# Transformer block with dilated attention and a convolved gated feed-forward network

A Trainium2 kernel in Tile, and a series of changes to it. Each change is traced through the code, then its result is given.

The kernel normalises `x`, keeps its transpose as the high and low parts `hh` and `hl`, and runs 48 attention blocks (six units of eight) that project, normalise, score and attend on PE, ACT, DVE and Pool. A list `plan` gives every stage a time; the stages are traced in sorted order, and `manual_schedule` keeps that order on the four engines, while DMAs issued from `nc.sync` may move. `second_phase` closes the weight pool `pw` and opens `pb` for the output projection and the residual tiles `x1`; a second norm then refills `hh` and `hl`. The feed-forward part interleaves `up` and `down` tasks, with `fetch` splitting weights ahead of their use. Tile orders engines by the tiles they touch, and a tag's `bufs` slots pass on when the last reader of a tile is done.

## The inputs

The reference program's inputs, by name, type and shape:

~~~text
x: float32 [1, 1024, 1024]
mixer_norm: float32 [1, 1024]
ffn_norm: float32 [1, 1024]
attn_w_in: float32 [1, 1024, 4608]
attn_q_gain: float32 [1, 3, 64]
attn_k_gain: float32 [1, 3, 64]
attn_w_out: float32 [1, 512, 1024]
conv_w_in: float32 [0, 1024, 2048]
conv_b_in: float32 [0, 2048]
conv_dw_w: float32 [0, 31, 1024]
conv_dw_b: float32 [0, 1024]
conv_ln_g: float32 [0, 1024]
conv_ln_b: float32 [0, 1024]
conv_w_out: float32 [0, 1024, 1024]
conv_b_out: float32 [0, 1024]
hgrn_w_in: float32 [0, 1024, 4096]
hgrn_lb_logits: float32 [1, 1024]
hgrn_norm_g: float32 [0, 1024]
hgrn_w_out: float32 [0, 1024, 1024]
ffn_w_up: float32 [1, 1024, 5632]
ffn_conv_w: float32 [1, 3, 5632]
ffn_conv_b: float32 [1, 5632]
ffn_w_down: float32 [1, 2816, 1024]
~~~

## The kernel

This version passes the check below.

~~~python
from contextlib import ExitStack
import concourse.bass as bass
import concourse.tile as tile
from concourse import mybir
from concourse.masks import make_identity
from concourse._compat import with_exitstack
F32 = mybir.dt.float32
F32R = mybir.dt.float32r
I32 = mybir.dt.int32
AF = mybir.ActivationFunctionType
ALU = mybir.AluOpType
AX = mybir.AxisListType
PSUM = bass.MemoryType.PSUM
DRAM = bass.MemoryType.DRAM
P = 128
S = 1024
D = 1024
KT = D // P
NH = 8
DH = 64
GW = NH * DH
DIL = (1, 4, 16)
F = 2816
NF = F // P
EPS = 1e-6
NEG = -1e30
WA = 12
WB = 12
LA = 2
T0 = 4
T = [-.55, 1.1, 1.2, 2.7, 3.05, 5.05, 6.5, 7.5, 7.6, 8.5, 9.5, 8.6]
@with_exitstack
def trunk(ctx: ExitStack, tc: tile.TileContext, x, mixer_norm, ffn_norm, w_in, q_gain, k_gain,
          w_out, w_up, conv_w, conv_b, w_down, out):
    nc = tc.nc
    const = ctx.enter_context(tc.tile_pool(name="const", bufs=1))
    hh = const.tile([P, KT, S], F32R, name="hh")
    hl = const.tile([P, KT, S], F32R, name="hl")
    ident = const.tile([P, P], F32, name="ident")
    make_identity(nc, ident)
    gbc = const.tile([P, D], F32, name="gbc")
    half = const.tile([P, 8], F32, name="half")
    nc.gpsimd.memset(half, -0.5)
    mask = const.tile([P, 2, P], F32, name="mask")
    nc.gpsimd.memset(mask, 0.0)
    nc.gpsimd.affine_select(out=mask[:, 0], in_=mask[:, 0], compare_op=ALU.is_ge, fill=NEG, base=0,
                            pattern=[[1, P]], channel_multiplier=-1)
    nc.gpsimd.affine_select(out=mask[:, 1], in_=mask[:, 1], compare_op=ALU.is_ge, fill=NEG, base=0,
                            pattern=[[-1, P]], channel_multiplier=1)
    mask2 = const.tile([P, P], F32, name="mask2")
    par = const.tile([P, P], I32, name="par")
    nc.gpsimd.iota(par, pattern=[[1, P]], base=0, channel_multiplier=1)
    nc.vector.tensor_scalar(par, par, 1, None, op0=ALU.bitwise_and)
    nc.vector.tensor_scalar(mask2, par, NEG, None, op0=ALU.mult)
    nc.gpsimd.affine_select(out=mask2, in_=mask2, compare_op=ALU.is_ge, fill=NEG, base=0,
                            pattern=[[-1, P]], channel_multiplier=1)
    gains = const.tile([P, 6], F32, name="gains")
    cw = const.tile([P, 4, 2 * NF], F32, name="cw")
    grow = const.tile([6, P], F32, name="grow")
    dram = ctx.enter_context(tc.tile_pool(name="dram", bufs=1, space=DRAM))
    ud = {(g, hf): dram.tile([S, 264], F32, name=f"ud{g}{hf}") for g in range(3) for hf in range(2)}
    od = dram.tile([S, GW], F32, name="od")
    small = ctx.enter_context(tc.tile_pool(name="small", bufs=4))
    def rstd(ss, n, count):
        t = small.tile([P, 8], F32, name="ms")
        r = small.tile([P, 8], F32, name="rs")
        nc.gpsimd.tensor_scalar(t[:, :n], ss, 1.0 / count, EPS, op0=ALU.mult, op1=ALU.add)
        nc.gpsimd.tensor_tensor(r[:, :n], t[:, :n], half[:, :n], op=ALU.pow)
        return r[:, :n]
    nc.sync.dma_start(gbc, mixer_norm.to_broadcast([P, D]))
    pw = tc.tile_pool(name="pw", bufs=1, side="left", reuse_waits="tile")
    AW = pw.__enter__()
    pa = tc.tile_pool(name="pa", bufs=1, side="right", reuse_waits="tile")
    A = pa.__enter__()
    ppa = tc.tile_pool(name="ppa", bufs=1, space=PSUM, reuse_waits="tile")
    PA = ppa.__enter__()
    class Normed:
        def __init__(self, i, xt):
            self.i, self.xt = i, xt
            self.n = A.tile([P, D], F32, name="xn", tag="sm", bufs=2)
            ss = small.tile([P, 1], F32, name="ss1")
            nc.scalar.activation(self.n, xt, AF.Square, accum_out=ss)
            self.r = rstd(ss, 1, D)
        def scale(self):
            nc.vector.scalar_tensor_tensor(self.n, self.xt, self.r, gbc, op0=ALU.mult, op1=ALU.mult)
        def turn(self, q):
            pt = PA.tile([P, 4, P], F32, name="xT", tag="s", bufs=2)
            for j in range(4):
                kt = 4 * q + j
                nc.tensor.transpose(pt[:, j], self.n[:, kt * P:(kt + 1) * P], ident)
            dst = (slice(None), slice(4 * q, 4 * q + 4), slice(self.i * P, (self.i + 1) * P))
            nc.scalar.copy(hh[dst], pt)
            nc.vector.tensor_sub(hl[dst], pt, hh[dst].bitcast(F32))
    for t in range(2):
        nc.sync.dma_start(grow[0:3, t * DH:(t + 1) * DH], q_gain)
        nc.sync.dma_start(grow[3:6, t * DH:(t + 1) * DH], k_gain)
    def toks(g, t, c):
        if g == 0:
            return t[..., c * P:(c + 1) * P]
        if g == 1:
            r, b = divmod(c, 2)
            return t[..., b * 512 + r:(b + 1) * 512:4]
        return t[..., c::8]
    def rows(g, t, c):
        if g == 0:
            return t[c * P:(c + 1) * P, :]
        if g == 1:
            r, b = divmod(c, 2)
            return t[b * 512:(b + 1) * 512, :].rearrange("(n r) c -> r n c", r=4)[r]
        return t.rearrange("(n r) c -> r n c", r=8)[c]
    units = [(0, 0), (1, 0), (2, 0), (1, 1), (2, 1), (0, 1)]
    last = {2: 0, 5: 1}
    Ws = {}
    def load_x(i):
        xt = A.tile([P, D], F32, name="xt", tag="pt", bufs=2)
        nc.sync.dma_start(xt, x[i * P:(i + 1) * P, :])
        return xt
    def load_w(u, kt):
        g, hf = units[u]
        raw = AW.tile([P, 3, 256], F32, name="raw", bufs=3)
        src = w_in[kt * P:(kt + 1) * P, g * 3 * GW:(g + 1) * 3 * GW]
        nc.sync.dma_start(raw, src.rearrange("p (t c) -> p t c", t=3)[:, :, hf * 256:(hf + 1) * 256])
        w = AW.tile([P, 2, 768], F32R, name="w", bufs=WA)
        rv = raw.rearrange("p t c -> p (t c)")
        nc.scalar.copy(w[:, 0], rv)
        (nc.vector if kt % 2 else nc.gpsimd).tensor_sub(w[:, 1], rv, w[:, 0].bitcast(F32))
        Ws[u, kt] = w
    class Block:
        def __init__(self, u, n):
            self.u = u
            self.g, self.hf = units[u]
            self.c = n
            self.has_prev = n > 0 if self.g == 0 else self.g == 1 and n % 2 == 1
            self.prev = None
            self.pT = {}
        def project(self, k):
            if k == 0:
                self.qk = PA.tile([P, 512], F32, name="qk", bufs=2)
            if k == 2:
                self.vp = PA.tile([P, 256], F32, name="vp", bufs=1)
            if k < KT:
                a, b = toks(self.g, hh[:, k], self.c), toks(self.g, hl[:, k], self.c)
                w = Ws[self.u, k]
                nc.tensor.matmul(self.qk, a, w[:, 0, :512], start=k == 0, stop=False)
                nc.tensor.matmul(self.qk, a, w[:, 1, :512], start=False, stop=False)
                nc.tensor.matmul(self.qk, b, w[:, 0, :512], start=False, stop=k == KT - 1)
            k -= 2
            if k >= 0:
                a, b = toks(self.g, hh[:, k], self.c), toks(self.g, hl[:, k], self.c)
                w = Ws[self.u, k]
                nc.tensor.matmul(self.vp, a, w[:, 0, 512:], start=k == 0, stop=False)
                nc.tensor.matmul(self.vp, a, w[:, 1, 512:], start=False, stop=False)
                nc.tensor.matmul(self.vp, b, w[:, 0, 512:], start=False, stop=k == KT - 1)
        def norm(self):
            sq = A.tile([P, 512], F32, name="sq", bufs=1)
            nc.scalar.activation(sq, self.qk, AF.Square)
            ss = small.tile([P, 8], F32, name="ss8")
            nc.vector.tensor_reduce(ss, sq.rearrange("p (h d) -> p h d", d=DH), axis=AX.X, op=ALU.add)
            self.r = rstd(ss, 8, DH)
        def scale(self):
            self.qn = A.tile([P, 8, DH], F32, name="qn", bufs=2)
            nc.vector.tensor_tensor(self.qn, self.qk.rearrange("p (h d) -> p h d", d=DH),
                                    self.r[:, :, None].to_broadcast([P, 8, DH]), op=ALU.mult)
        def values(self):
            self.v = v = A.tile([P, 4, 2, DH], F32R, name="v", bufs=4)
            vv = self.vp.rearrange("p (h d) -> p h d", h=4)
            nc.scalar.copy(v[:, :, 0], vv)
            nc.vector.tensor_sub(v[:, :, 1], vv, v[:, :, 0].bitcast(F32))
        def kept(self):
            self.kT = kT = A.tile([P, 2, 2, 2 * P], F32R, name="kT", bufs=3)
            if self.has_prev:
                for z in range(2):
                    nc.gpsimd.tensor_copy(kT[:, z, :, :P], self.prev.kT[:, z, :, P:])
        def heads_T(self):
            g = self.g
            tr = PA.tile([P, 4, P], F32, name="tr", tag="tr", bufs=2)
            for j in range(4):
                nc.tensor.transpose(tr[:, j], self.qn[:, 2 * j:2 * j + 2], ident)
            self.qT = qT = A.tile([P, 2, 2, P], F32R, name="qT", bufs=2)
            kT = self.kT
            gq, gk = gains[:, g:g + 1], gains[:, 3 + g:4 + g]
            nc.scalar.activation(qT[:, 0], tr[:, 0:2], AF.Copy, scale=gq)
            nc.vector.scalar_tensor_tensor(qT[:, 1], tr[:, 0:2], gq, qT[:, 0].bitcast(F32),
                                           op0=ALU.mult, op1=ALU.subtract)
            kc = kT[:, :, :, P:]
            nc.scalar.activation(kc[:, 0], tr[:, 2:4], AF.Copy, scale=gk)
            nc.vector.scalar_tensor_tensor(kc[:, 1], tr[:, 2:4], gk, kc[:, 0].bitcast(F32),
                                           op0=ALU.mult, op1=ALU.subtract)
        def scores(self):
            g, hf, c = self.g, self.hf, self.c
            self.lo = lo = 0 if self.has_prev else P
            self.nk = 2 if self.has_prev else 1
            sc = [PA.tile([P, 2, 2 * P], F32, name=f"s{e}", tag="s", bufs=2) for e in range(2)]
            for p in range(2):
                for n, (zq, zk) in enumerate(((0, 0), (0, 1), (1, 0))):
                    for e in range(2):
                        hd = slice(e * DH, (e + 1) * DH)
                        nc.tensor.matmul(sc[e][:, p, lo:], self.qT[hd, zq, p], self.kT[hd, zk, p, lo:],
                                         start=n == 0, stop=n == 2)
            if self.u not in last:
                st = A.tile([P, 264], F32, name="ust", bufs=3)
            else:
                self.mt = A.tile([P, 3, 264], F32, name="mt", bufs=2)
                for z, gg in enumerate([gg for gg in range(3) if gg != g]):
                    nc.sync.dma_start(self.mt[:, z], rows(g, ud[gg, hf], c))
                st = self.mt[:, 2]
            self.st = st
            self.sm = sm = A.tile([P, 4, 2 * P], F32, name="sm", tag="sm", bufs=2)
            m = mask.rearrange("p a b -> p (a b)")[:, lo:] if g < 2 else mask2
            for h in range(4):
                p, e = divmod(h, 2)
                nc.vector.tensor_tensor_reduce(
                    out=sm[:, h, lo:], in0=sc[e][:, p, lo:], in1=m, op0=ALU.add, op1=ALU.min,
                    scale=-1.0, scalar=3e38, accum_out=st[:, 256 + h:257 + h])
                nc.scalar.activation(sm[:, h, lo:], sm[:, h, lo:], AF.Exp, scale=-1.0,
                                     bias=st[:, 256 + h:257 + h], accum_out=st[:, 260 + h:261 + h])
        def weights_T(self, p):
            lo, nk = self.lo, self.nk
            pt = PA.tile([P, 2, nk, P], F32, name="pt", tag="tr", bufs=2)
            for e in range(2):
                for j in range(nk):
                    nc.tensor.transpose(pt[:, e, j], self.sm[:, 2 * p + e, lo + j * P:lo + (j + 1) * P],
                                        ident)
            self.pT[p] = pT = A.tile([P, 2, 2, nk, P], F32R, name="pT", tag="pt", bufs=2)
            nc.scalar.copy(pT[:, 0], pt)
            nc.vector.tensor_sub(pT[:, 1], pt, pT[:, 0].bitcast(F32))
        def attend(self, p):
            g, hf, c = self.g, self.hf, self.c
            nk, pT, st = self.nk, self.pT[p], self.st
            vs = (self.prev.v, self.v) if self.has_prev else (self.v,)
            if p == 0:
                self.uo = PA.tile([P, 4, 2, DH], F32, name="u", bufs=1)
            uo = self.uo
            for e in range(2):
                h = 2 * p + e
                for j in range(nk):
                    nc.tensor.matmul(uo[:, h], pT[:, 0, e, j], vs[j][:, h],
                                     start=j == 0, stop=False)
                    nc.tensor.matmul(uo[:, h, 0], pT[:, 1, e, j], vs[j][:, h, 0],
                                     start=False, stop=j == nk - 1)
            if p == 0:
                return
            nc.vector.tensor_reduce(st[:, 0:256].rearrange("p (h d) -> p h d", h=4),
                                    uo.rearrange("p h z d -> p h d z"), axis=AX.X, op=ALU.add)
            if self.u in last:
                self.merge()
            else:
                nc.sync.dma_start(rows(g, ud[g, hf], c), st)
        def merge_weights(self):
            if self.u not in last:
                return
            mt = self.mt
            nm = small.tile([P, 4], F32, name="nm")
            neg, sums = mt[:, :, 256:260], mt[:, :, 260:264]
            nc.vector.tensor_reduce(nm, neg.rearrange("p g h -> p h g"), axis=AX.X, op=ALU.min)
            e = small.tile([P, 3, 4], F32, name="e")
            nc.vector.tensor_tensor(e, nm[:, None, :].to_broadcast([P, 3, 4]), neg, op=ALU.subtract)
            nc.scalar.activation(e, e, AF.Exp)
            z3 = small.tile([P, 3, 4], F32, name="z3")
            nc.gpsimd.tensor_tensor(z3, e, sums, op=ALU.mult)
            z = small.tile([P, 4], F32, name="z")
            nc.gpsimd.tensor_add(z, z3[:, 0], z3[:, 1])
            nc.gpsimd.tensor_add(z, z, z3[:, 2])
            self.e, self.z = e, z
        def merge_others(self):
            if self.u not in last:
                return
            mt = self.mt
            rz = small.tile([P, 4], F32, name="rz")
            nc.vector.reciprocal(rz, self.z)
            self.f = f = small.tile([P, 3, 4], F32, name="f")
            nc.gpsimd.tensor_tensor(f, self.e, rz[:, None, :].to_broadcast([P, 3, 4]), op=ALU.mult)
            self.o3 = o3 = A.tile([P, 2, 4, DH], F32, name="o3", bufs=1)
            for gg in range(2):
                nc.gpsimd.tensor_tensor(o3[:, gg], mt[:, gg, 0:256].rearrange("p (h d) -> p h d", h=4),
                                        f[:, gg, :, None].to_broadcast([P, 4, DH]), op=ALU.mult)
            nc.gpsimd.tensor_add(o3[:, 0], o3[:, 0], o3[:, 1])
        def merge(self):
            hf = self.hf
            o = A.tile([P, 4, DH], F32, name="o", bufs=2)
            nc.vector.tensor_tensor(o, self.st[:, 0:256].rearrange("p (h d) -> p h d", h=4),
                                    self.f[:, 2, :, None].to_broadcast([P, 4, DH]), op=ALU.mult)
            nc.gpsimd.tensor_add(o, o, self.o3[:, 0])
            self.o = o.rearrange("p h d -> p (h d)")
            if self is not blocks[-1]:
                nc.sync.dma_start(rows(self.g, od, self.c)[:, hf * 256:(hf + 1) * 256], self.o)
    plan = []
    def at(t, f, *args):
        plan.append((t, len(plan), f, args))
    xs = {}
    def get_x(i):
        xs[i] = load_x(i)
    def first(i):
        xs[i] = Normed(i, xs[i])
    def tp_gains():
        tp = PA.tile([P, 512], F32, name="tp", tag="tr", bufs=2)
        nc.tensor.transpose(tp[:, :6], grow, ident[:6, :6])
        nc.vector.tensor_scalar(gains[:, 0:3], tp[:, 0:3], DH ** -0.5, None, op0=ALU.mult)
        nc.vector.tensor_copy(gains[:, 3:6], tp[:, 3:6])
    blocks = [Block(u, n) for u in range(6) for n in range(8)]
    for i in range(8):
        at(8 * i - 9, get_x, i)
        at(8 * i - 8.5, first, i)
        at(8 * i - 3.6, lambda i: xs[i].scale(), i)
        at(8 * i - 3.5, lambda i: xs[i].turn(0), i)
        at(8 * i - 3.4, lambda i: xs[i].turn(1), i)
    at(-1, tp_gains)
    SP = WA - KT
    for u in range(6):
        for kt in range(KT):
            if u == 0:
                at(-4 + kt * 0.1, load_w, u, kt)
            elif kt < SP:
                at(64 * u - 32 + 4 * kt, load_w, u, kt)
            else:
                at(64 * u - KT + (kt - SP) + 2 + .9, load_w, u, kt)
    for i, b in enumerate(blocks):
        b.prev = blocks[i - 1] if b.has_prev else None
        for k in range(KT + 2):
            at(8 * i + k, b.project, k)
        e = 8 * i + 8
        at(e + T[0], b.norm)
        at(e + T[1], b.values)
        at(e + T[2], b.kept)
        at(e + T[3], b.scale)
        at(e + T[4], b.heads_T)
        at(e + T[5], b.scores)
        at(e + T[6], b.weights_T, 0)
        at(e + T[7], b.weights_T, 1)
        at(e + T[8], b.merge_weights)
        at(e + T[9], b.attend, 0)
        at(e + T[10], b.attend, 1)
        at(e + T[11], b.merge_others)
    Bs = {}
    wo = {}
    N = 8 * len(blocks)
    def second_phase():
        nonlocal pw
        pw.__exit__(None, None, None)
        pw = tc.tile_pool(name="pb", bufs=1, side="left", reuse_waits="tile")
        Bs["B"] = B = pw.__enter__()
        nc.sync.dma_start(gbc, ffn_norm.to_broadcast([P, D]))
        for kt in range(4):
            wo[kt] = split(w_out[kt * P:(kt + 1) * P, :], [P, D])
        Bs["x1"] = [B.tile([P, D], F32, name=f"x1_{i}", tag="x1", bufs=8) for i in range(8)]
        for i in range(8):
            nc.sync.dma_start(Bs["x1"][i], x[i * P:(i + 1) * P, :])
    nsplit = [0]
    def split(src, shape):
        B = Bs["B"]
        raw = B.tile(shape, F32, name="wraw", bufs=2)
        nc.sync.dma_start(raw, src)
        h = B.tile(shape, F32R, name="wh", tag="w", bufs=WB)
        l = B.tile(shape, F32R, name="wl", tag="w", bufs=WB)
        nc.scalar.copy(h, raw)
        nsplit[0] += 1
        (nc.vector if nsplit[0] in (2, 4) else nc.gpsimd).tensor_sub(l, raw, h.bitcast(F32))
        return h, l
    ols, oTs, ys, n2 = {}, {}, {}, {}
    def load_o(i):
        ol = A.tile([P, GW], F32, name="ol", tag="qn", bufs=2)
        w = GW if i < 7 else 256
        nc.sync.dma_start(ol[:, :w], od[i * P:(i + 1) * P, :w])
        ols[i] = ol
    def turn_o(i):
        tr = PA.tile([P, 4, P], F32, name="otr", tag="tr", bufs=2)
        for j in range(4):
            src = blocks[-1].o[:, (j - 2) * P:(j - 1) * P] if i == 7 and j > 1 else ols[i][:, j * P:(j + 1) * P]
            nc.tensor.transpose(tr[:, j], src, ident)
        oTs[i] = oT = A.tile([P, 2, 4, P], F32R, name="oT", tag="pt", bufs=2)
        nc.scalar.copy(oT[:, 0], tr)
        nc.vector.tensor_sub(oT[:, 1], tr, oT[:, 0].bitcast(F32))
    def out_project(i, hf):
        y = PA.tile([P, 512], F32, name="y", tag="qk", bufs=2)
        oT = oTs[i]
        cs = slice(hf * 512, (hf + 1) * 512)
        for kt in range(4):
            wh, wl = wo[kt]
            nc.tensor.matmul(y, oT[:, 0, kt], wh[:, cs], start=kt == 0, stop=False)
            nc.tensor.matmul(y, oT[:, 0, kt], wl[:, cs], start=False, stop=False)
            nc.tensor.matmul(y, oT[:, 1, kt], wh[:, cs], start=False, stop=kt == 3)
        x1 = Bs["x1"][i]
        nc.vector.tensor_add(x1[:, cs], x1[:, cs], y)
    at(N + 1.05, second_phase)
    for i in range(8):
        t = N + T0 + 6 * i
        at(t - 6.5, load_o, i)
        at(t - 1.2, turn_o, i)
        at(t, out_project, i, 0)
        at(t + 3, out_project, i, 1)
        at(t + 3.1, lambda i: n2.update({i: Normed(i, Bs["x1"][i])}), i)
        at(t + 6.4, lambda i: n2[i].scale(), i)
        at(t + 8.5, lambda i: n2[i].turn(0), i)
        at(t + 8.6, lambda i: n2[i].turn(1), i)
    ET = mybir.EngineType
    ctx.enter_context(tc.manual_schedule(engines={ET.PE, ET.Activation, ET.DVE, ET.Pool}))
    for _, _, f, args in sorted(plan, key=lambda x: x[:2]):
        f(*args)
    ppa.__exit__(None, None, None)
    pa.__exit__(None, None, None)
    B, x1 = Bs["B"], Bs["x1"]
    pc = tc.tile_pool(name="pc", bufs=1, side="right", reuse_waits="tile")
    E = pc.__enter__()
    ppb = tc.tile_pool(name="ppb", bufs=1, space=PSUM, reuse_waits="tile")
    PB = ppb.__enter__()
    crow = E.tile([2 * NF, 4, P], F32, name="crow")
    nc.sync.dma_start(crow[:, 0:3], conv_w.rearrange("k (j p) -> j k p", p=P))
    nc.sync.dma_start(crow[:, 3], conv_b.rearrange("o (j p) -> (o j) p", p=P))
    C = 2
    NC = NF // C
    tasks = []
    for c in range(NC):
        a, b = c * C, c * C + 1
        if c < NC - 1:
            tasks += [("up", a)] + [("down", c - 1, i) for i in range(8) if c] + \
                [("up", NF + a), ("up", b), ("up", NF + b)]
        else:
            tasks += [("up", a), ("up", NF + a)] + [("down", c - 1, i) for i in range(4)] + \
                [("up", b), ("up", NF + b)] + [("down", c - 1, i) for i in range(4, 8)] + \
                [("down", c, i) for i in range(8)]
    need = []
    for t in tasks:
        if t[0] == "up":
            need.append(t)
        elif t[2] == 0:
            need += [("wd", t[1] * C), ("wd", t[1] * C + 1)]
    have = {}
    nxt = [0]
    def fetch(upto):
        while nxt[0] <= min(upto, len(need) - 1):
            k, j = need[nxt[0]]
            nxt[0] += 1
            if k == "up":
                have[k, j] = split(w_up[:, j * P:(j + 1) * P].rearrange("(k p) f -> p k f", p=P), [P, KT, P])
            else:
                have[k, j] = split(w_down[j * P:(j + 1) * P, :], [P, D])
    gates, G = {}, {}
    def up(ft):
        fetch(need.index(("up", ft)) + LA)
        wh, wl = have["up", ft]
        u = PB.tile([P, 2, 512], F32, name="u", tag="up", bufs=2)
        for t in range(2):
            for kt in range(KT):
                for n, (w, a) in enumerate(((wh, hh), (wh, hl), (wl, hh))):
                    nc.tensor.matmul(u[:, t], w[:, kt], a[:, kt, t * 512:(t + 1) * 512],
                                     start=kt == 0 and n == 0, stop=kt == KT - 1 and n == 2)
        u = u.rearrange("p a b -> p (a b)")
        c = E.tile([P, S], F32, name="c", tag="t", bufs=4)
        nc.scalar.activation(c, u, AF.Identity, scale=cw[:, 2, ft:ft + 1], bias=cw[:, 3, ft:ft + 1])
        for k in (1, 2):
            nc.vector.scalar_tensor_tensor(c[:, k:], u[:, :S - k], cw[:, 2 - k, ft:ft + 1], c[:, k:],
                                           op0=ALU.mult, op1=ALU.add)
        if ft < NF:
            nc.scalar.activation(c, c, AF.Silu)
            gates[ft] = c
            return
        j = ft - NF
        nc.vector.tensor_mul(c, gates[j], c)
        gh = E.tile([P, S], F32R, name="gh", tag="g", bufs=8)
        gl = E.tile([P, S], F32R, name="gl", tag="g", bufs=8)
        nc.scalar.copy(gh, c)
        nc.vector.tensor_sub(gl, c, gh.bitcast(F32))
        G[j] = gh, gl
    def down(c, i):
        if i == 0:
            fetch(need.index(("wd", c * C + 1)) + LA)
        ts = slice(i * P, (i + 1) * P)
        y = PB.tile([P, 2, 512], F32, name="y", tag="dn", bufs=2)
        for n in range(C):
            j = c * C + n
            (gh, gl), (wh, wl) = G[j], have["wd", j]
            for hf in range(2):
                cs = slice(hf * 512, (hf + 1) * 512)
                nc.tensor.matmul(y[:, hf], gh[:, ts], wh[:, cs], start=n == 0, stop=False)
                nc.tensor.matmul(y[:, hf], gh[:, ts], wl[:, cs], start=False, stop=False)
                nc.tensor.matmul(y[:, hf], gl[:, ts], wh[:, cs], start=False, stop=n == C - 1)
        nc.vector.tensor_add(x1[i], x1[i], y.rearrange("p a b -> p (a b)"))
        if c == NC - 1:
            nc.sync.dma_start(out[ts, :], x1[i])
    fetch(1)
    for k in range(4):
        cp = PB.tile([P, 512], F32, name="cp", tag="up", bufs=2)
        nc.tensor.transpose(cp[:, :2 * NF], crow[:, k], ident[:2 * NF, :2 * NF])
        nc.vector.tensor_copy(cw[:, k], cp[:, :2 * NF])
    for t in tasks:
        (up if t[0] == "up" else down)(*t[1:])
    ppb.__exit__(None, None, None)
    pc.__exit__(None, None, None)
    pw.__exit__(None, None, None)
_INS = ["x", "mixer_norm", "ffn_norm", "attn_w_in", "attn_q_gain", "attn_k_gain", "attn_w_out",
        "ffn_w_up", "ffn_conv_w", "ffn_conv_b", "ffn_w_down"]
_SQUEEZE = {"x", "attn_w_in", "attn_q_gain", "attn_k_gain", "attn_w_out", "ffn_w_up", "ffn_conv_w",
            "ffn_w_down"}
def kernel(**inputs):
    import numpy as np
    import concourse.bacc as bacc
    from concourse.bass_utils import run_bass_kernel_spmd
    nc = bacc.Bacc("TRN2", target_bir_lowering=False, num_devices=1, dynamic_dma_scratch_size=1024)
    arrays, args = {}, []
    for name in _INS:
        a = np.asarray(inputs[name])
        if name in _SQUEEZE:
            a = a.reshape(a.shape[1:])
        a = np.ascontiguousarray(a)
        arrays[f"in_{name}"] = a
        args.append(nc.dram_tensor(f"in_{name}", a.shape, mybir.dt.from_np(a.dtype),
                                   kind="ExternalInput").ap())
    o = nc.dram_tensor("out", (S, D), F32, kind="ExternalOutput").ap()
    with tile.TileContext(nc) as tc:
        trunk(tc, *args, o)
    r = run_bass_kernel_spmd(nc, [arrays], core_ids=[0])
    return r.results[0]["out"].reshape(1, S, D)
~~~

## The check

Each version is built for the chip and then run in the instruction-level simulator with its race detector on. The run must end, and the outputs must be finite and agree with the reference within bounds. A version can fail by a data race (a PSUM bank conflict among them), a semaphore race, a deadlock, NaN or inf, wrong values, a read of memory that it has not written, or a refusal by the build. The simulator fills memory that was never written with NaN and refuses most reads of bytes that still belong to an earlier tile. Tile gives a tile its slot at its first write; tiles of one tag take their slots in the order in which the code first writes them, while other ready work may be reordered; a deadlock over slots is found when the kernel is built.

## Change 1, to the kernel above

~~~diff
--- before.py
+++ after.py
@@ -381,10 +381,10 @@
             nc.tensor.matmul(y, oT[:, 1, kt], wh[:, cs], start=False, stop=kt == 3)
         x1 = Bs["x1"][i]
         nc.vector.tensor_add(x1[:, cs], x1[:, cs], y)
-    at(N + 1.05, second_phase)
+    at(N + T0 - 8, second_phase)
     for i in range(8):
         t = N + T0 + 6 * i
-        at(t - 6.5, load_o, i)
+        at(t - 8, load_o, i)
         at(t - 1.2, turn_o, i)
         at(t, out_project, i, 0)
         at(t + 3, out_project, i, 1)
~~~

The change schedules `second_phase` at `N + T0 - 8` and each `load_o` at `t - 8`, both earlier than before. Two things are to be checked: whether every `project` call that reads a `w` tile of `pw` comes before `second_phase` closes that pool, and whether the `ol` and `qn` tiles can share the two slots of tag `qn` without a circular wait.

`N` is 384, and block 47 has `project(k)` at 376 + k for k from 0 to 9. `second_phase`, at 380, follows `project(4)` but precedes `project(5)` to `project(9)`, which read the `w` tiles of `kt` 3 to 7; `kt` 5 is last read at 383, `kt` 7 at 385. `pw` takes 82,944 bytes per partition and `pb` 90,112; beside the 65,536 of `hh` and `hl` both cannot fit in 224 KiB, so `pb` must take over `pw`'s bytes.

ACT has `nc.scalar.copy(h, raw)` of `split` at 380. It waits for `pb`'s bytes, and so for `project(7)` to `project(9)`. PE has these behind `weights_T(0)` of block 46 at 382.5, which transposes `sm`. ACT writes `sm` with the `Exp` of `scores` at 381.05, behind the copy. The circle is closed.

In tag `qn`, block 47's tile (386.7) follows `ol` 0 and `ol` 1 and needs the slot that `turn_o(0)` frees at 386.8. Nothing ahead of `turn_o(0)` on PE needs that tile, so this place only waits.

Verdict: it deadlocks.

Result: the version deadlocked.

~~~text
DeadlockException: Deadlock detected!
  line 509, in kernel: with tile.TileContext(nc) as tc:
~~~

## Change 2, to the kernel above

~~~diff
--- before.py
+++ after.py
@@ -67,7 +67,6 @@
         nc.gpsimd.tensor_scalar(t[:, :n], ss, 1.0 / count, EPS, op0=ALU.mult, op1=ALU.add)
         nc.gpsimd.tensor_tensor(r[:, :n], t[:, :n], half[:, :n], op=ALU.pow)
         return r[:, :n]
-    nc.sync.dma_start(gbc, mixer_norm.to_broadcast([P, D]))
     pw = tc.tile_pool(name="pw", bufs=1, side="left", reuse_waits="tile")
     AW = pw.__enter__()
     pa = tc.tile_pool(name="pa", bufs=1, side="right", reuse_waits="tile")
@@ -91,9 +90,6 @@
             dst = (slice(None), slice(4 * q, 4 * q + 4), slice(self.i * P, (self.i + 1) * P))
             nc.scalar.copy(hh[dst], pt)
             nc.vector.tensor_sub(hl[dst], pt, hh[dst].bitcast(F32))
-    for t in range(2):
-        nc.sync.dma_start(grow[0:3, t * DH:(t + 1) * DH], q_gain)
-        nc.sync.dma_start(grow[3:6, t * DH:(t + 1) * DH], k_gain)
     def toks(g, t, c):
         if g == 0:
             return t[..., c * P:(c + 1) * P]
@@ -293,18 +289,21 @@
     def first(i):
         xs[i] = Normed(i, xs[i])
     def tp_gains():
+        for t in range(2):
+            nc.sync.dma_start(grow[0:3, t * DH:(t + 1) * DH], q_gain)
+            nc.sync.dma_start(grow[3:6, t * DH:(t + 1) * DH], k_gain)
         tp = PA.tile([P, 512], F32, name="tp", tag="tr", bufs=2)
         nc.tensor.transpose(tp[:, :6], grow, ident[:6, :6])
         nc.vector.tensor_scalar(gains[:, 0:3], tp[:, 0:3], DH ** -0.5, None, op0=ALU.mult)
         nc.vector.tensor_copy(gains[:, 3:6], tp[:, 3:6])
     blocks = [Block(u, n) for u in range(6) for n in range(8)]
     for i in range(8):
-        at(8 * i - 9, get_x, i)
-        at(8 * i - 8.5, first, i)
-        at(8 * i - 3.6, lambda i: xs[i].scale(), i)
-        at(8 * i - 3.5, lambda i: xs[i].turn(0), i)
-        at(8 * i - 3.4, lambda i: xs[i].turn(1), i)
-    at(-1, tp_gains)
+        at(8 * i - 12 if i else -20, get_x, i)
+        at(8 * i - 8.5 if i > 1 else -19 + 15.45 * i, first, i)
+        at(8 * i - 5.5 if i else -18, lambda i: xs[i].scale(), i)
+        at(8 * i - 3.5 if i else -17, lambda i: xs[i].turn(0), i)
+        at(8 * i - 3.4 if i else -16.9, lambda i: xs[i].turn(1), i)
+    at(2.5, tp_gains)
     SP = WA - KT
     for u in range(6):
         for kt in range(KT):
@@ -334,28 +333,30 @@
     Bs = {}
     wo = {}
     N = 8 * len(blocks)
+    def load_wo(kt):
+        wo[kt] = A.tile([P, D], F32, name="wraw", tag="wraw", bufs=2)
+        nc.sync.dma_start(wo[kt], w_out[kt * P:(kt + 1) * P, :])
     def second_phase():
         nonlocal pw
         pw.__exit__(None, None, None)
         pw = tc.tile_pool(name="pb", bufs=1, side="left", reuse_waits="tile")
         Bs["B"] = B = pw.__enter__()
+        Bs["x1"] = [None] * 8
         nc.sync.dma_start(gbc, ffn_norm.to_broadcast([P, D]))
-        for kt in range(4):
-            wo[kt] = split(w_out[kt * P:(kt + 1) * P, :], [P, D])
-        Bs["x1"] = [B.tile([P, D], F32, name=f"x1_{i}", tag="x1", bufs=8) for i in range(8)]
-        for i in range(8):
-            nc.sync.dma_start(Bs["x1"][i], x[i * P:(i + 1) * P, :])
-    nsplit = [0]
-    def split(src, shape):
+    def split_wo(kt):
+        wo[kt] = split(wo[kt], nc.vector if kt % 2 else nc.gpsimd)
+        if kt < 2:
+            load_wo(kt + 2)
+    def split(raw, eng):
         B = Bs["B"]
-        raw = B.tile(shape, F32, name="wraw", bufs=2)
-        nc.sync.dma_start(raw, src)
-        h = B.tile(shape, F32R, name="wh", tag="w", bufs=WB)
-        l = B.tile(shape, F32R, name="wl", tag="w", bufs=WB)
+        h = B.tile(list(raw.shape), F32R, name="wh", tag="w", bufs=WB)
+        l = B.tile(list(raw.shape), F32R, name="wl", tag="w", bufs=WB)
         nc.scalar.copy(h, raw)
-        nsplit[0] += 1
-        (nc.vector if nsplit[0] in (2, 4) else nc.gpsimd).tensor_sub(l, raw, h.bitcast(F32))
+        eng.tensor_sub(l, raw, h.bitcast(F32))
         return h, l
+    def load_x1(i):
+        Bs["x1"][i] = Bs["B"].tile([P, D], F32, name=f"x1_{i}", tag="x1", bufs=8)
+        tc.keep_in_program_order(nc.sync.dma_start(Bs["x1"][i], x[i * P:(i + 1) * P, :]))
     ols, oTs, ys, n2 = {}, {}, {}, {}
     def load_o(i):
         ol = A.tile([P, GW], F32, name="ol", tag="qn", bufs=2)
@@ -381,17 +382,22 @@
             nc.tensor.matmul(y, oT[:, 1, kt], wh[:, cs], start=False, stop=kt == 3)
         x1 = Bs["x1"][i]
         nc.vector.tensor_add(x1[:, cs], x1[:, cs], y)
+    at(N - 12, load_wo, 0)
+    at(N - 11.9, load_wo, 1)
     at(N + 1.05, second_phase)
+    for kt in range(4):
+        at(N + 1.2 + 0.7 * kt, split_wo, kt)
     for i in range(8):
         t = N + T0 + 6 * i
         at(t - 6.5, load_o, i)
+        at(t - 0.3, load_x1, i)
         at(t - 1.2, turn_o, i)
         at(t, out_project, i, 0)
         at(t + 3, out_project, i, 1)
         at(t + 3.1, lambda i: n2.update({i: Normed(i, Bs["x1"][i])}), i)
         at(t + 6.4, lambda i: n2[i].scale(), i)
-        at(t + 8.5, lambda i: n2[i].turn(0), i)
-        at(t + 8.6, lambda i: n2[i].turn(1), i)
+        at(t + 9.2, lambda i: n2[i].turn(0), i)
+        at(t + 9.3, lambda i: n2[i].turn(1), i)
     ET = mybir.EngineType
     ctx.enter_context(tc.manual_schedule(engines={ET.PE, ET.Activation, ET.DVE, ET.Pool}))
     for _, _, f, args in sorted(plan, key=lambda x: x[:2]):
@@ -431,9 +437,13 @@
             k, j = need[nxt[0]]
             nxt[0] += 1
             if k == "up":
-                have[k, j] = split(w_up[:, j * P:(j + 1) * P].rearrange("(k p) f -> p k f", p=P), [P, KT, P])
+                src = w_up[:, j * P:(j + 1) * P].rearrange("(k p) f -> p k f", p=P)
+                raw = E.tile([P, KT, P], F32, name="uraw", tag="raw", bufs=3)
             else:
-                have[k, j] = split(w_down[j * P:(j + 1) * P, :], [P, D])
+                src = w_down[j * P:(j + 1) * P, :]
+                raw = E.tile([P, D], F32, name="draw", tag="raw", bufs=3)
+            nc.sync.dma_start(raw, src)
+            have[k, j] = split(raw, nc.gpsimd)
     gates, G = {}, {}
     def up(ft):
         fetch(need.index(("up", ft)) + LA)
~~~

The change reschedules the `x` and gain loads, moves raw weight tiles to `A` and `E`, and loads each `x1` tile separately. Two things are to be checked: whether `gbc` holds `mixer_norm` before the first `Normed.scale` reads it, and whether `xt` and `pT` tiles can share the two slots of tag `pt` without a circular wait between engines.

The diff deletes `nc.sync.dma_start(gbc, mixer_norm.to_broadcast([P, D]))`, and no other line reads `mixer_norm`. What still writes `gbc` is the DMA of `ffn_norm` in `second_phase`, at `N + 1.05` = 385.05. `Normed.scale` multiplies by `gbc` in its `scalar_tensor_tensor`, for tile 0 at -18 and for tile 7 at 50.5. All eight are traced before the only write, so no dependency makes them wait for one. The DVE instruction at -18 reads `gbc` while it has never been written.

In tag `pt`, `xt` i is held until `scale` at 8 * i - 5.5, and a block's `pT` tiles until its `attend` calls. Block 0 asks for its second `pT` at 15.5, while `xt` 3 (until 18.5) and its first `pT` hold the two slots. `attend(0)` at 16.5 frees one; nothing ahead of it on PE needs the ACT copy that waits. The later blocks repeat this, so there is no circle. The build succeeds, and the run stops at the first `scale`.

Verdict: it reads memory that it has not written, or goes out of bounds.

Result: the version read memory that it had not written, or went out of bounds.

~~~text
RuntimeError: Attempt to read data for sbuf tensor gbc_65 (id: 9) accessed memory that's uninitialized
~~~

## Change 3, to the kernel above

~~~diff
--- before.py
+++ after.py
@@ -132,7 +132,6 @@
             self.c = n
             self.has_prev = n > 0 if self.g == 0 else self.g == 1 and n % 2 == 1
             self.prev = None
-            self.pT = {}
         def project(self, k):
             if k == 0:
                 self.qk = PA.tile([P, 512], F32, name="qk", bufs=2)
@@ -221,12 +220,12 @@
                 for j in range(nk):
                     nc.tensor.transpose(pt[:, e, j], self.sm[:, 2 * p + e, lo + j * P:lo + (j + 1) * P],
                                         ident)
-            self.pT[p] = pT = A.tile([P, 2, 2, nk, P], F32R, name="pT", tag="pt", bufs=2)
+            self.pT = pT = A.tile([P, 2, 2, nk, P], F32R, name="pT", tag="pt", bufs=2)
             nc.scalar.copy(pT[:, 0], pt)
             nc.vector.tensor_sub(pT[:, 1], pt, pT[:, 0].bitcast(F32))
         def attend(self, p):
             g, hf, c = self.g, self.hf, self.c
-            nk, pT, st = self.nk, self.pT[p], self.st
+            nk, pT, st = self.nk, self.pT, self.st
             vs = (self.prev.v, self.v) if self.has_prev else (self.v,)
             if p == 0:
                 self.uo = PA.tile([P, 4, 2, DH], F32, name="u", bufs=1)
@@ -343,8 +342,6 @@
         for kt in range(4):
             wo[kt] = split(w_out[kt * P:(kt + 1) * P, :], [P, D])
         Bs["x1"] = [B.tile([P, D], F32, name=f"x1_{i}", tag="x1", bufs=8) for i in range(8)]
-        for i in range(8):
-            nc.sync.dma_start(Bs["x1"][i], x[i * P:(i + 1) * P, :])
     nsplit = [0]
     def split(src, shape):
         B = Bs["B"]
@@ -362,6 +359,7 @@
         w = GW if i < 7 else 256
         nc.sync.dma_start(ol[:, :w], od[i * P:(i + 1) * P, :w])
         ols[i] = ol
+        nc.sync.dma_start(Bs["x1"][i], x[i * P:(i + 1) * P, :])
     def turn_o(i):
         tr = PA.tile([P, 4, P], F32, name="otr", tag="tr", bufs=2)
         for j in range(4):
@@ -381,10 +379,10 @@
             nc.tensor.matmul(y, oT[:, 1, kt], wh[:, cs], start=False, stop=kt == 3)
         x1 = Bs["x1"][i]
         nc.vector.tensor_add(x1[:, cs], x1[:, cs], y)
-    at(N + 1.05, second_phase)
+    at(N + T0 - 8, second_phase)
     for i in range(8):
         t = N + T0 + 6 * i
-        at(t - 6.5, load_o, i)
+        at(t - 8, load_o, i)
         at(t - 1.2, turn_o, i)
         at(t, out_project, i, 0)
         at(t + 3, out_project, i, 1)
~~~

The change keeps one `self.pT` per block, runs `second_phase` and `load_o` earlier, and moves each `x1` load into `load_o`. Two things are to be checked: whether `attend(p)` reads the `pT` tile that `weights_T` made for the same `p`, and whether the last `project` read of a `w` tile precedes the close of `pw`.

`weights_T(0)` and `weights_T(1)` stand at e + 6.5 and e + 7.5, ahead of `attend(0)` at e + 8.5, and both assign `self.pT`. `attend(0)` therefore reads the tile of p = 1, which would give heads 0 and 1 the weights of heads 2 and 3. That fault shows only in computed values; the one below stops the build and is met first.

Block 47 has `project(k)` at 376 + k, up to 385. `second_phase` closes `pw` at 380, after `project(4)`; the `w` tiles of `kt` 5, 6 and 7 are last read at 383, 384 and 385. `pb` (90,112 bytes) replaces `pw` (82,944), as both cannot stand beside the 65,536 of `hh` and `hl` in 224 KiB.

ACT's `nc.scalar.copy(h, raw)` at 380 waits for `pb`'s bytes, and so for `project(7)` to `project(9)`. PE holds these behind `weights_T(0)` of block 46 at 382.5. That call waits for `sm`, which ACT's `Exp` at 381.05 writes behind the copy. Each engine waits for the other: a deadlock.

Verdict: it deadlocks.

Result: the version deadlocked.

~~~text
DeadlockException: Deadlock detected!
  line 507, in kernel: with tile.TileContext(nc) as tc:
~~~

## Change 4, to the kernel above

~~~diff
--- before.py
+++ after.py
@@ -67,7 +67,6 @@
         nc.gpsimd.tensor_scalar(t[:, :n], ss, 1.0 / count, EPS, op0=ALU.mult, op1=ALU.add)
         nc.gpsimd.tensor_tensor(r[:, :n], t[:, :n], half[:, :n], op=ALU.pow)
         return r[:, :n]
-    nc.sync.dma_start(gbc, mixer_norm.to_broadcast([P, D]))
     pw = tc.tile_pool(name="pw", bufs=1, side="left", reuse_waits="tile")
     AW = pw.__enter__()
     pa = tc.tile_pool(name="pa", bufs=1, side="right", reuse_waits="tile")
@@ -91,9 +90,6 @@
             dst = (slice(None), slice(4 * q, 4 * q + 4), slice(self.i * P, (self.i + 1) * P))
             nc.scalar.copy(hh[dst], pt)
             nc.vector.tensor_sub(hl[dst], pt, hh[dst].bitcast(F32))
-    for t in range(2):
-        nc.sync.dma_start(grow[0:3, t * DH:(t + 1) * DH], q_gain)
-        nc.sync.dma_start(grow[3:6, t * DH:(t + 1) * DH], k_gain)
     def toks(g, t, c):
         if g == 0:
             return t[..., c * P:(c + 1) * P]
@@ -112,7 +108,7 @@
     last = {2: 0, 5: 1}
     Ws = {}
     def load_x(i):
-        xt = A.tile([P, D], F32, name="xt", tag="pt", bufs=2)
+        xt = A.tile([P, D], F32, name="xt", tag="wraw", bufs=2)
         nc.sync.dma_start(xt, x[i * P:(i + 1) * P, :])
         return xt
     def load_w(u, kt):
@@ -290,21 +286,26 @@
     xs = {}
     def get_x(i):
         xs[i] = load_x(i)
+        if i == 0:
+            nc.sync.dma_start(gbc, mixer_norm.to_broadcast([P, D]))
     def first(i):
         xs[i] = Normed(i, xs[i])
     def tp_gains():
+        for t in range(2):
+            nc.sync.dma_start(grow[0:3, t * DH:(t + 1) * DH], q_gain)
+            nc.sync.dma_start(grow[3:6, t * DH:(t + 1) * DH], k_gain)
         tp = PA.tile([P, 512], F32, name="tp", tag="tr", bufs=2)
         nc.tensor.transpose(tp[:, :6], grow, ident[:6, :6])
         nc.vector.tensor_scalar(gains[:, 0:3], tp[:, 0:3], DH ** -0.5, None, op0=ALU.mult)
         nc.vector.tensor_copy(gains[:, 3:6], tp[:, 3:6])
     blocks = [Block(u, n) for u in range(6) for n in range(8)]
     for i in range(8):
-        at(8 * i - 9, get_x, i)
-        at(8 * i - 8.5, first, i)
-        at(8 * i - 3.6, lambda i: xs[i].scale(), i)
-        at(8 * i - 3.5, lambda i: xs[i].turn(0), i)
-        at(8 * i - 3.4, lambda i: xs[i].turn(1), i)
-    at(-1, tp_gains)
+        at(8 * i - 12 if i else -20, get_x, i)
+        at(8 * i - 8.5 if i > 1 else -19 + 15.45 * i, first, i)
+        at(8 * i - 5.5 if i else -18, lambda i: xs[i].scale(), i)
+        at(8 * i - 3.5 if i else -17, lambda i: xs[i].turn(0), i)
+        at(8 * i - 3.4 if i else -16.9, lambda i: xs[i].turn(1), i)
+    at(2.5, tp_gains)
     SP = WA - KT
     for u in range(6):
         for kt in range(KT):
@@ -334,28 +335,30 @@
     Bs = {}
     wo = {}
     N = 8 * len(blocks)
+    def load_wo(kt):
+        wo[kt] = A.tile([P, D], F32, name="wraw", tag="wraw", bufs=2)
+        nc.sync.dma_start(wo[kt], w_out[kt * P:(kt + 1) * P, :])
     def second_phase():
         nonlocal pw
         pw.__exit__(None, None, None)
         pw = tc.tile_pool(name="pb", bufs=1, side="left", reuse_waits="tile")
         Bs["B"] = B = pw.__enter__()
+        Bs["x1"] = [None] * 8
         nc.sync.dma_start(gbc, ffn_norm.to_broadcast([P, D]))
-        for kt in range(4):
-            wo[kt] = split(w_out[kt * P:(kt + 1) * P, :], [P, D])
-        Bs["x1"] = [B.tile([P, D], F32, name=f"x1_{i}", tag="x1", bufs=8) for i in range(8)]
-        for i in range(8):
-            nc.sync.dma_start(Bs["x1"][i], x[i * P:(i + 1) * P, :])
-    nsplit = [0]
-    def split(src, shape):
+    def split_wo(kt):
+        wo[kt] = split(wo[kt], nc.vector if kt % 2 else nc.gpsimd)
+        if kt < 2:
+            load_wo(kt + 2)
+    def split(raw, eng):
         B = Bs["B"]
-        raw = B.tile(shape, F32, name="wraw", bufs=2)
-        nc.sync.dma_start(raw, src)
-        h = B.tile(shape, F32R, name="wh", tag="w", bufs=WB)
-        l = B.tile(shape, F32R, name="wl", tag="w", bufs=WB)
+        h = B.tile(list(raw.shape), F32R, name="wh", tag="w", bufs=WB)
+        l = B.tile(list(raw.shape), F32R, name="wl", tag="w", bufs=WB)
         nc.scalar.copy(h, raw)
-        nsplit[0] += 1
-        (nc.vector if nsplit[0] in (2, 4) else nc.gpsimd).tensor_sub(l, raw, h.bitcast(F32))
+        eng.tensor_sub(l, raw, h.bitcast(F32))
         return h, l
+    def load_x1(i):
+        Bs["x1"][i] = Bs["B"].tile([P, D], F32, name=f"x1_{i}", tag="x1", bufs=8)
+        tc.keep_in_program_order(nc.sync.dma_start(Bs["x1"][i], x[i * P:(i + 1) * P, :]))
     ols, oTs, ys, n2 = {}, {}, {}, {}
     def load_o(i):
         ol = A.tile([P, GW], F32, name="ol", tag="qn", bufs=2)
@@ -381,17 +384,22 @@
             nc.tensor.matmul(y, oT[:, 1, kt], wh[:, cs], start=False, stop=kt == 3)
         x1 = Bs["x1"][i]
         nc.vector.tensor_add(x1[:, cs], x1[:, cs], y)
+    at(N - 12, load_wo, 0)
+    at(N - 11.9, load_wo, 1)
     at(N + 1.05, second_phase)
+    for kt in range(4):
+        at(N + 1.2 + 0.7 * kt, split_wo, kt)
     for i in range(8):
         t = N + T0 + 6 * i
         at(t - 6.5, load_o, i)
+        at(t - 0.3, load_x1, i)
         at(t - 1.2, turn_o, i)
         at(t, out_project, i, 0)
         at(t + 3, out_project, i, 1)
         at(t + 3.1, lambda i: n2.update({i: Normed(i, Bs["x1"][i])}), i)
         at(t + 6.4, lambda i: n2[i].scale(), i)
-        at(t + 8.5, lambda i: n2[i].turn(0), i)
-        at(t + 8.6, lambda i: n2[i].turn(1), i)
+        at(t + 9.2, lambda i: n2[i].turn(0), i)
+        at(t + 9.3, lambda i: n2[i].turn(1), i)
     ET = mybir.EngineType
     ctx.enter_context(tc.manual_schedule(engines={ET.PE, ET.Activation, ET.DVE, ET.Pool}))
     for _, _, f, args in sorted(plan, key=lambda x: x[:2]):
@@ -431,9 +439,13 @@
             k, j = need[nxt[0]]
             nxt[0] += 1
             if k == "up":
-                have[k, j] = split(w_up[:, j * P:(j + 1) * P].rearrange("(k p) f -> p k f", p=P), [P, KT, P])
+                src = w_up[:, j * P:(j + 1) * P].rearrange("(k p) f -> p k f", p=P)
+                raw = E.tile([P, KT, P], F32, name="uraw", tag="raw", bufs=3)
             else:
-                have[k, j] = split(w_down[j * P:(j + 1) * P, :], [P, D])
+                src = w_down[j * P:(j + 1) * P, :]
+                raw = E.tile([P, D], F32, name="draw", tag="raw", bufs=3)
+            nc.sync.dma_start(raw, src)
+            have[k, j] = split(raw, nc.gpsimd)
     gates, G = {}, {}
     def up(ft):
         fetch(need.index(("up", ft)) + LA)
~~~

The change reschedules the input loads, moves `xt` and the `w_out` staging tiles to tag `wraw` in `A`, stages FFN weights in `E`, and loads `x1` per tile. Two things are to be checked: whether `gbc` holds the right norm weights at every `Normed.scale`, and whether each `wraw` slot is released by instructions ordered before those that need its next tile.

`get_x(0)`, at -20, issues the DMA of `mixer_norm` into `gbc`. The eight first-phase `scale` calls run from -18 to 8 * 7 - 5.5 = 50.5, so each is traced after that write and waits for it. The only other write is `ffn_norm` in `second_phase` at 385.05. It waits for those eight reads, and the second-phase `scale` calls, from 394.4 on, wait for it. Every `scale` has the weights of its own phase.

Tag `wraw` has two slots. `xt` i is last read by `scale` at 8 * i - 5.5 (-18 for i = 0), and `xt` i + 2 is asked for at 8 * i + 4, later in every case. The last `xt` is done at 50.5, so `load_wo(0)` and `load_wo(1)` at 372 and 372.1 find both slots free.

`split_wo(0)` at 385.2 places the copy and the subtraction that read raw 0, and only then calls `load_wo(2)`; `split_wo(1)` at 385.9 does the same with raw 1 and `load_wo(3)`. The last pair is split at 387.3, ahead of `out_project(0, 0)` at 388.

Verdict: it passes the check.

Result: the version passed the check.

## Change 5, on top of change 4

~~~diff
--- before.py
+++ after.py
@@ -24,8 +24,8 @@
 NF = F // P
 EPS = 1e-6
 NEG = -1e30
-WA = 12
-WB = 12
+WA = 11
+WB = 10
 LA = 2
 T0 = 4
 T = [-.55, 1.1, 1.2, 2.7, 3.05, 5.05, 6.5, 7.5, 7.6, 8.5, 9.5, 8.6]
@@ -108,7 +108,7 @@
     last = {2: 0, 5: 1}
     Ws = {}
     def load_x(i):
-        xt = A.tile([P, D], F32, name="xt", tag="wraw", bufs=2)
+        xt = A.tile([P, D], F32, name="xt", tag="wraw", bufs=4)
         nc.sync.dma_start(xt, x[i * P:(i + 1) * P, :])
         return xt
     def load_w(u, kt):
@@ -194,7 +194,7 @@
                         nc.tensor.matmul(sc[e][:, p, lo:], self.qT[hd, zq, p], self.kT[hd, zk, p, lo:],
                                          start=n == 0, stop=n == 2)
             if self.u not in last:
-                st = A.tile([P, 264], F32, name="ust", bufs=3)
+                st = A.tile([P, 264], F32, name="ust", bufs=2)
             else:
                 self.mt = A.tile([P, 3, 264], F32, name="mt", bufs=2)
                 for z, gg in enumerate([gg for gg in range(3) if gg != g]):
@@ -336,7 +336,7 @@
     wo = {}
     N = 8 * len(blocks)
     def load_wo(kt):
-        wo[kt] = A.tile([P, D], F32, name="wraw", tag="wraw", bufs=2)
+        wo[kt] = A.tile([P, D], F32, name="wraw", tag="wraw", bufs=4)
         nc.sync.dma_start(wo[kt], w_out[kt * P:(kt + 1) * P, :])
     def second_phase():
         nonlocal pw
@@ -346,9 +346,7 @@
         Bs["x1"] = [None] * 8
         nc.sync.dma_start(gbc, ffn_norm.to_broadcast([P, D]))
     def split_wo(kt):
-        wo[kt] = split(wo[kt], nc.vector if kt % 2 else nc.gpsimd)
-        if kt < 2:
-            load_wo(kt + 2)
+        wo[kt] = split(wo[kt], nc.gpsimd if kt == 1 else nc.vector)
     def split(raw, eng):
         B = Bs["B"]
         h = B.tile(list(raw.shape), F32R, name="wh", tag="w", bufs=WB)
@@ -370,7 +368,7 @@
         for j in range(4):
             src = blocks[-1].o[:, (j - 2) * P:(j - 1) * P] if i == 7 and j > 1 else ols[i][:, j * P:(j + 1) * P]
             nc.tensor.transpose(tr[:, j], src, ident)
-        oTs[i] = oT = A.tile([P, 2, 4, P], F32R, name="oT", tag="pt", bufs=2)
+        oTs[i] = oT = A.tile([P, 2, 4, P], F32R, name="oT", tag="wraw", bufs=4)
         nc.scalar.copy(oT[:, 0], tr)
         nc.vector.tensor_sub(oT[:, 1], tr, oT[:, 0].bitcast(F32))
     def out_project(i, hf):
@@ -384,20 +382,19 @@
             nc.tensor.matmul(y, oT[:, 1, kt], wh[:, cs], start=False, stop=kt == 3)
         x1 = Bs["x1"][i]
         nc.vector.tensor_add(x1[:, cs], x1[:, cs], y)
-    at(N - 12, load_wo, 0)
-    at(N - 11.9, load_wo, 1)
     at(N + 1.05, second_phase)
     for kt in range(4):
-        at(N + 1.2 + 0.7 * kt, split_wo, kt)
+        at(N - 12, load_wo, kt)
+        at(N + (1.2, 1.3, 3.2, 3.3)[kt], split_wo, kt)
     for i in range(8):
         t = N + T0 + 6 * i
-        at(t - 6.5, load_o, i)
+        at(t - 8, load_o, i)
         at(t - 0.3, load_x1, i)
-        at(t - 1.2, turn_o, i)
+        at(t - 3.1, turn_o, i)
         at(t, out_project, i, 0)
         at(t + 3, out_project, i, 1)
         at(t + 3.1, lambda i: n2.update({i: Normed(i, Bs["x1"][i])}), i)
-        at(t + 6.4, lambda i: n2[i].scale(), i)
+        at(t + 5.9, lambda i: n2[i].scale(), i)
         at(t + 9.2, lambda i: n2[i].turn(0), i)
         at(t + 9.3, lambda i: n2[i].turn(1), i)
     ET = mybir.EngineType
~~~

The change resizes several tags, loads all four `w_out` tiles ahead, puts `oT` in tag `wraw`, and shifts second-phase times. Two things are to be checked: whether `turn_o` can get a `wraw` slot for `oT` without waiting on instructions ordered after it, and whether ten slots of tag `w` cover every `split` result still to be read when `fetch` runs ahead.

`load_wo` runs for all four `kt` at `N - 12` = 372, so the four slots of tag `wraw` hold the four raw `w_out` tiles. Their readers are the copy and subtraction of `split`, from `split_wo` at 385.2, 385.3, 387.2 and 387.3. `turn_o(0)` stands at 388 - 3.1 = 384.9, before any of them, and its `oT` is of tag `wraw` too.

The first write of `oT` is `nc.scalar.copy(oT[:, 0], tr)` on ACT. It needs a fifth slot of four. The earliest release needs `nc.scalar.copy(h, raw)` of `split_wo(0)`, which is also on ACT and later in the order kept by `manual_schedule`. ACT waits for an instruction behind itself, and the build deadlocks.

Tag `w` is not at fault. The `w_out` pairs hold eight of ten slots until `out_project(7, 1)`, which is traced before any feed-forward `split`. In the feed-forward part the peak is five results, first at `up(21)`: pairs 18 and 19 of `w_down`, two of `w_up`, and pair 20. That is exactly ten slots.

Verdict: it deadlocks.

Result: the version deadlocked.

~~~text
DeadlockException: Deadlock detected!
Tile oT_6934 (needed by I-6935, InstTensorCopy from kernel.py::372) is waiting for a slot of tag 'wraw' of pool 'pa' (bufs=4); all of that tag's slots are held by wraw_6663, wraw_6665, wraw_6667, wraw_6669.
If the tiles on a line above must be live at the same time, raise bufs= for their tag or give some of them another tag.
  line 518, in kernel: with tile.TileContext(nc) as tc:
~~~
